# A change to a kernel

A Trainium2 kernel in raw Bass. Each change is traced through the code before it is run; then its result is given, and at the end why.

## The inputs

From the reference program:

~~~python
D_MODEL = 1024
BATCH = 1
SEQ = 512
DEPTH = 1
HEAD_DIM = 64
LRU_WIDTH = D_MODEL // 2
LRU_BLOCKS = 8
LRU_BLOCK_DIM = LRU_WIDTH // LRU_BLOCKS
CONV_WIDTH = 4
LRU_C = 8.0
NSA_HEADS = D_MODEL // 128
NSA_KV_HEADS = 2
NSA_GROUP = NSA_HEADS // NSA_KV_HEADS
NSA_WIDTH = NSA_HEADS * HEAD_DIM
NSA_KV_WIDTH = NSA_KV_HEADS * HEAD_DIM
CMP_LEN = 32
CMP_STRIDE = 16
SLC_LEN = 64
N_SELECT = 16
WINDOW = 512
SLC_Q_CHUNK = 32
FOX_HEADS = D_MODEL // 128
FOX_WIDTH = FOX_HEADS * HEAD_DIM
Q_BLOCK = 128
D_MIX = LRU_WIDTH + NSA_WIDTH + FOX_WIDTH
IN_SPLITS = (LRU_WIDTH, LRU_WIDTH,
             NSA_WIDTH, NSA_KV_WIDTH, NSA_KV_WIDTH, NSA_KV_WIDTH, NSA_KV_WIDTH, NSA_KV_WIDTH, NSA_KV_WIDTH,
             3 * NSA_HEADS, NSA_WIDTH,
             FOX_WIDTH, FOX_WIDTH, FOX_WIDTH, FOX_HEADS, FOX_WIDTH)
D_IN = sum(IN_SPLITS)
IN_OFFSETS = tuple(int(o) for o in np.cumsum(IN_SPLITS)[:-1])
NORM_EPS = 1e-6
NEG_INF = -1e30
FORCE_SCORE = 1e9
def setup_inputs(seed: int = 0) -> dict:
    key = jax.random.key(seed)
    ks = jax.random.split(key, 22)
    f32 = jnp.float32
    def nrm(k, shape, scale):
        return jax.random.normal(k, shape, f32) * scale
    L = DEPTH
    a0 = jax.random.uniform(ks[10], (L, LRU_WIDTH), f32, 0.9, 0.999)
    return {
        'x': nrm(ks[0], (BATCH, SEQ, D_MODEL), 1.0),
        'norm_g': 1.0 + nrm(ks[1], (L, D_MODEL), 0.1),
        'w_in': nrm(ks[2], (L, D_MODEL, D_IN), D_MODEL ** -0.5),
        'w_out': nrm(ks[3], (L, D_MIX, D_MODEL), D_MIX ** -0.5),
        'conv_w': nrm(ks[4], (L, CONV_WIDTH, LRU_WIDTH), CONV_WIDTH ** -0.5),
        'conv_b': nrm(ks[5], (L, LRU_WIDTH), 0.02),
        'lru_wa': nrm(ks[6], (L, LRU_BLOCKS, LRU_BLOCK_DIM, LRU_BLOCK_DIM), LRU_BLOCK_DIM ** -0.5),
        'lru_ba': nrm(ks[7], (L, LRU_WIDTH), 0.1),
        'lru_wx': nrm(ks[8], (L, LRU_BLOCKS, LRU_BLOCK_DIM, LRU_BLOCK_DIM), LRU_BLOCK_DIM ** -0.5),
        'lru_bx': nrm(ks[9], (L, LRU_WIDTH), 0.1),
        'lru_lambda': jnp.log(a0) - jnp.log1p(-a0),
        'nsa_q_g': 1.0 + nrm(ks[11], (L, HEAD_DIM), 0.1),
        'nsa_k_g': 1.0 + nrm(ks[12], (L, 3, HEAD_DIM), 0.1),
        'cmp_pe_k': nrm(ks[13], (L, CMP_LEN, HEAD_DIM), 0.1),
        'cmp_pe_v': nrm(ks[14], (L, CMP_LEN, HEAD_DIM), 0.1),
        'cmp_wk': nrm(ks[15], (L, CMP_LEN, HEAD_DIM, HEAD_DIM), (CMP_LEN * HEAD_DIM) ** -0.5),
        'cmp_wv': nrm(ks[16], (L, CMP_LEN, HEAD_DIM, HEAD_DIM), (CMP_LEN * HEAD_DIM) ** -0.5),
        'nsa_gate_b': nrm(ks[17], (L, 3 * NSA_HEADS), 0.1),
        'fox_q_g': 1.0 + nrm(ks[18], (L, HEAD_DIM), 0.1),
        'fox_k_g': 1.0 + nrm(ks[19], (L, HEAD_DIM), 0.1),
        'fox_f_b': 2.0 + nrm(ks[20], (L, FOX_HEADS), 0.5),
    }
def setup_inputs(seed=0):
    import zlib
    import numpy as np
    out = dict(_drawn_inputs(seed))
    spreads = {}
    factors = {'conv_b': 3.551,
     'lru_ba': 8.0,
     'lru_bx': 8.0,
     'nsa_q_g': 8.0,
     'nsa_k_g': 8.0,
     'cmp_pe_k': 8.0,
     'cmp_pe_v': 3.499,
     'nsa_gate_b': 8.0,
     'fox_q_g': 5.491,
     'fox_k_g': 5.369}
    for name, (base, spread) in spreads.items():
        noise = np.random.default_rng([zlib.crc32(name.encode()), seed]).standard_normal(out[name].shape)
        drawn = base * np.exp(spread * noise) if base else spread * noise
        out[name] = jnp.asarray(drawn.astype(out[name].dtype))
    for name, factor in factors.items():
        out[name] = (out[name] * factor).astype(out[name].dtype)
    return out
~~~

## The kernel

This version passes the check below. Parts that the changes do not touch are left out, as marked.

~~~python
from contextlib import ExitStack
import numpy as np
import concourse.bass as bass
from concourse import mybir
F32 = mybir.dt.float32
F32R = mybir.dt.float32r
BF16 = mybir.dt.bfloat16
ACT = mybir.ActivationFunctionType
ALU = mybir.AluOpType
AX = mybir.AxisListType
P = 128
SEQ, D = 512, 1024
HD = 64
KT = D // P
NT = SEQ // P
LRU_T = 512 // P
# ... lines 17 to 27 left out
CHUNKS = ([("u", j) for j in range(4)] + [("kc", 0), ("vc", 0), ("ks", 0), ("kw", 0)]
          + [("nq", j) for j in range(4)] + [("vn", j) for j in range(3)] + [("zl", j) for j in range(4)]
          + [("fq", j) for j in range(4)] + [("fk", 0), ("vf", 0), ("vf", 1)] + [("fk", j) for j in range(1, 4)]
          + [("vf", 2), ("vf", 3)] + [("zn", j) for j in range(4)] + [("zf", j) for j in range(4)])
N_IN = len(CHUNKS)
N_STREAM = N_IN + ET
AT = {x: c for c, x in enumerate(CHUNKS)}
NSA_NORMED = 6
NORMED = [c for c, (kind, _) in enumerate(CHUNKS) if kind in ("ks", "kw", "nq", "fq", "fk")]
TOKEN_MAJOR = {"vn": 3, "vf": 2}
FG_W = HEADS + 3 * HEADS
VN_W = 2 * KVH * HD + FG_W
VN_P = VN_W // TOKEN_MAJOR["vn"]
NSA_END = AT["zl", 3] + 1
# ... lines 42 to 47 left out
S_RING, P_RING, M_RING, R_RING = 4, 6, 8, 4
KEYS = 3 * P
PT_W = (NT - 1) * KEYS + NT * P
MIDDLE = 3
COLS = {"u": 0, "zl": 512, "nq": 1024, "kc": 1536, "vc": 1664, "ks": 1792, "vs": 1920, "kw": 2048, "vw": 2176,
        "gl": 2304, "zn": 2328, "fq": 2840, "fk": 3352, "vf": 3864, "fl": 4376, "zf": 4384}
CH = {}
_at = 0
for _n, _w in (("norm_g", KT), ("conv_w", CONV * LRU_T), ("conv_b", LRU_T), ("ba", LRU_T), ("bx", 2 * LRU_T),
               ("lam", LRU_T), ("nq_g", 1), ("fq_g", 1), ("ks_g", 1), ("kw_g", 1), ("fk_g", 1), ("kcmp_g", 1),
               ("fg_b", FG_W), ("pe_k", CMP_LEN // 2), ("pe_v", CMP_LEN // 2)):
    CH[_n] = _at
    _at += _w
# ... lines 61 to 68 stand in the diff
POOL_SQUARES, ACT_SQUARES, VECTOR_SQUARES = (0, 1), (2, 3, 4, 5), (6, 7)
X_PARTS = KT // 2
QUARTER = P // NT
WARM_UP = 12
GATES_AT = {("u", 2): 0, ("u", 3): 1, ("kc", 0): 3}
GAIN = {"ks": "ks_g", "kw": "kw_g", "nq": "nq_g", "fq": "fq_g", "fk": "fk_g"}
def program(nc, xT, x_tok, w_in, w_out, chan, const, lru_w, cmp_w, out):
    ctx = ExitStack()
    with ctx:
        def sem(name):
            return ctx.enter_context(nc.semaphore(name))
        def sb(name, shape, dt=F32, where=ctx):
            return where.enter_context(nc.sbuf_tensor(name, shape, dt))
# ... lines 82 to 94 left out
        y_lru = sb("y_lru", [P, LRU_T, SEQ])
# ... lines 96 to 101 left out
        eps1, eps64, one1, half_eps = small[:, 0:1], small[:, 1:2], small[:, 2:3], small[:, 3:5]
        csp = sb("csp", [P, 2, LRU_T])
# ... lines 104 to 116 left out
        v_blocks = sb("v_blocks", [P, KVH, GROUP * HD])
        cmp_stat = sb("cmp_stat", [P, 3, HEADS])
        with ExitStack() as v:
            xh = sb("xh", [P, KT, SEQ], F32R, v)
            xl = sb("xl", [P, KT, SEQ], F32R, v)
            with ExitStack() as m:
                q_nsa = sb("q_nsa", [P, HEADS, SEQ], F32R, m)
                k_nsa = sb("k_nsa", [P, 2 * KVH, 2, SEQ], F32R, m)
                cmp_w_sb = sb("cmp_w_sb", [P, 2, CMP_STRIDE // 2, 2 * HD], F32, m)
                kv_pair = sb("kv_pair", [P, 2, KVH + 1, SEQ], F32, m)
                with ExitStack() as w:
# ... lines 128 to 136 stand in the diff
                    k_cmp_w = sb("k_cmp_w", [HD, KVH, CMP_PAD], F32, w)
                    cmp_late = sb("cmp_late", [HD, KVH + 1, CMP_PAD], F32, w)
                    lru_w_sb = sb("lru_w_sb", [P, 2, LRU_T, HD], F32, w)
                    kv_cm = sb("kv_cm", [P, 2, SEQ], F32, w)
                with ExitStack() as w:
                    v_fox = sb("v_fox", [P, NT, HEADS * HD], F32, w)
                    o_fox = sb("o_fox", [P, HEADS // 2, SEQ], F32, w)
                    probs = sb("probs", [P, P_RING - 2, SEQ], F32, w)
                    with ExitStack() as p:
                        parts_fox = sb("parts_fox", [P, 4, SEQ], F32R, p)
                    pT = sb("pT", [P, 2, 2, PT_W], F32, w)
# ... lines 148 to 169 left out
        wh_ready, wl_ready, w_used = sem("wh_ready"), sem("wl_ready"), sem("w_used")
        xh_ready, xl_ready, x_sq = sem("xh_ready"), sem("xl_ready"), sem("x_sq")
        x_sq_pool, x_sq_act, sel_set, zeros_ready = sem("x_sq_pool"), sem("x_sq_act"), sem("sel_set"), sem("zeros_ready")
        x_sum, rms_seed, rms_ready = sem("x_sum"), sem("rms_seed"), sem("rms_ready")
        rstd_spread, rcol_ready, rstd_ready = sem("rstd_spread"), sem("rcol_ready"), sem("rstd_ready")
        small_consts = sem("small_consts")
        proj_done, proj_read = sem("proj_done"), sem("proj_read")
        pad_ready = sem("pad_ready")
        conv_first, conv_done = sem("conv_first"), sem("conv_done")
        lru_gates, lru_sig, lru_tau = sem("lru_gates"), sem("lru_sig"), sem("lru_tau")
        lam_act, csp_ready = sem("lam_act"), sem("csp_ready")
# ... lines 181 to 186 stand in the diff
        kv_shifted = [sem("kv_shifted_k"), sem("kv_shifted_v")]
        pe_placed, cmp_prod, cmp_moved = sem("pe_placed"), sem("cmp_prod"), sem("cmp_moved")
        cmp_evac, cmp_sq, cmp_mean, cmp_std = sem("cmp_evac"), sem("cmp_sq"), sem("cmp_mean"), sem("cmp_std")
        k_cmp_n, k_cmp_hr, k_cmp_ready = sem("k_cmp_n"), sem("k_cmp_hr"), sem("k_cmp_ready")
        v_cmp_T, v_cmp_ready = sem("v_cmp_T"), sem("v_cmp_ready")
        sq_ready, sq_high, sq_low = sem("sq_ready"), sem("sq_high"), sem("sq_low")
        norm_mean, norm_seed = sem("norm_mean"), sem("norm_seed")
        c_placed, zeros_placed = [sem(f"c_placed{i}") for i in range(HEADS // 2)], sem("zeros_placed")
        q_placed, fox_consts = [sem(f"q_placed{i}") for i in range(HEADS // 2)], sem("fox_consts")
        normed, h_ready, l_ready, stacked = sem("normed"), sem("h_ready"), sem("l_ready"), sem("stacked")
        cmp_s, cmp_shift, cmp_exp, cmp_p = sem("cmp_s"), sem("cmp_shift"), sem("cmp_exp"), sem("cmp_p")
# ... lines 198 to 207 left out
            def link(ins):
                n[0] += 1
                ins.then_inc(s, 1)
                eng().wait_ge(s, n[0])
# ... lines 212 to 214 left out
        def width(c):
            return KT * VN_P if c < N_IN and CHUNKS[c][0] == "vn" else D
        def proj_bank(unit):
            first = max(proj_units(c) for c in (0, NSA_END, FOX_END) if proj_units(c) <= unit)
# ... lines 219 to 225 left out
            return NORMED.index(c)
        def stack_copies(c):
            return 4 * c
        def norm_parts(c):
            return parts_nsa if nth_normed(c) < NSA_NORMED else parts_fox
        tile_sel = o_nsa[:, 0, :].rearrange("p (t q) -> p t q", t=NT)
        rms, rms_sq, rms_w = (work[:, i * P:(i + 1) * P] for i in range(3))
        def x_square(k):
            return o_nsa[:, k + 1, :] if k < NT - 1 else y_lru[:, k - (NT - 1), :] if k < KT - 1 else sq[:, :]
        def wait_x(eng, k):
# ... lines 236 to 241 stand in the diff
            return slice((1 - s) * HD, (1 - s) * HD + 3)
        def query_and_ones(h):
            if h // 2 in Q_SLOT:
                return wl[:, Q_SLOT[h // 2] % HL, h % 2 * SEQ:(h % 2 + 1) * SEQ]
            return q_first[:, h % 2, :]
        def wait_slot(eng, c):
            k = c - HL
            if k >= N_IN:
                eng.wait_ge(w_used, k - N_IN + 1)
            elif k >= 0:
# ... lines 252 to 282 left out
        def split_outputs(e):
            order = [x for i in range(4, 8) for x in older_outputs(i) + ((LRU_T + i - 1,) if i > 4 else ())]
            return (order + [LRU_T + 7]).index(e) + 1
        def z_raw(i):
            return qr[:, i % 2, :] if i < 4 else probs[:, i - 4, :]
# ... lines 288 to 291 left out
        def output_tile(e):
            if e < LRU_T:
                return lambda y: y[:, e, :], y_lru[:, e, :]
            i = e - LRU_T
# ... lines 296 to 307 left out
        def probs_of(u, a, b):
            slot = u % P_RING
            spare = {P_RING - 2: work, P_RING - 1: std}
            return spare[slot][:, a:b] if slot in spare else probs[:, slot, a:b]
# ... lines 312 to 323 left out
        def _(sp):
# ... lines 325 to 331 left out
            def stack(c):
                kind, j = CHUNKS[c]
# ... lines 334 to 337 left out
                for s in range(2):
                    own, other = half_of(s), half_of(1 - s)
                    if kind in ("nq", "fq"):
                        q = (q_nsa if kind == "nq" else q_fox)[:, 2 * j + s, :]
                        copies = ((q[own, :], parts[own, 2, :]), (q[other, :], parts[own, 3, :]))
                    elif kind == "fk":
                        k = k_fox[:, 2 * j + s, :, :]
                        copies = ((k[own, :, :], parts[own, 2:4, :]), (k[other, 0, :], parts[own, 2, :]))
                    else:
                        k = k_nsa[:, s + (KVH if kind == "kw" else 0), :, :]
# ... lines 348 to 350 left out
            def place_queries(i):
                if i == 0:
                    sp.wait_ge(stacked, 16 * stack_copies(nth_normed(AT["fq", 1]) + 1))
# ... lines 354 to 400 left out
            for c in range(4, N_STREAM + 6):
# ... lines 402 to 413 left out
                if k == AT["fq", 2]:
# ... lines 415 to 417 left out
                if k == AT["vf", 3]:
# ... lines 419 to 429 left out
        def _(pool):
# ... lines 431 to 435 left out
            nc.gpsimd.memset(one1, 1.0).then_inc(small_consts, 1)
            nc.gpsimd.memset(ones, 1.0).then_inc(ones_ready, 1)
            nc.gpsimd.memset(mask_row[:, 0:SEQ - P], 0.0)
            for k in POOL_SQUARES:
                wait_x(pool, k)
                nc.gpsimd.tensor_tensor(x_square(k), x_raw[:, k, :], x_raw[:, k, :], ALU.mult).then_inc(x_sq_pool, 1)
# ... lines 442 to 457 left out
            for j in range(LRU_T):
                nc.gpsimd.memset(u_pad[j][:, 0:CONV - 1], 0.0).then_inc(pad_ready, 1)
            def scale_probs(first, last):
                for u in range(first, last):
# ... lines 462 to 465 left out
                    gate = gates[:, t, HEADS + 3 * h + b:HEADS + 3 * h + b + 1] if group == "nsa" else one1
                    nc.gpsimd.tensor_scalar(p, p, rcp[:, q % R_RING, u % 2:u % 2 + 1], gate,
                                            ALU.mult, ALU.mult).then_inc(p_scaled, 1)
# ... lines 469 to 472 left out
        def _(act):
            link = chain(lambda: act, "act_chain")
            def split_ahead(c):
                if c + AHEAD != AT["vn", 2]:
# ... lines 477 to 485 left out
            def rsqrt_seed(x, scale, y, y2, w, rows=P):
                big = scale != 1.0
                link(act.activation(y, x, ACT.Ln, bias=(eps64 if big else eps1)[0:rows, :], scale=scale))
                link(act.activation(y, y, ACT.Exp, scale=-0.5))
                act.activation(y2, y, ACT.Square)
                return act.activation(w, x, ACT.Identity, bias=half_eps[0:rows, int(big):int(big) + 1],
                                      scale=-0.5 * scale)
            def before(c):
                kind, j = CHUNKS[c]
                if kind == "u":
                    act.wait_ge(proj_read, proj_units(c) + 1)
                    if j == 0:
                        act.wait_ge(pad_ready, LRU_T)
                    act.activation(xc[j][:, :], u_pad[j][:, 0:SEQ], ACT.Identity, bias=ch("conv_b", j),
                                   scale=ch("conv_w", j)).then_inc(conv_first, 1)
# ... lines 501 to 508 left out
            def zl_sigmoid(j):
# ... lines 510 to 512 left out
                act.activation(zl_gated(j), y_lru[:, j, :], ACT.Sigmoid).then_inc(zl_sig, 1)
            def lru_sigmoids(j):
# ... lines 515 to 517 left out
                    act.activation(tau[j][:, :], gate_banks(j)[0][:, :], ACT.Sigmoid, bias=ch("ba", j)).then_inc(lru_sig, 1)
                    for b in range(2):
                        own, other = half_of(b), half_of(1 - b)
                        act.activation(ig[j][own, :], gate_banks(j)[1][other, :], ACT.Sigmoid,
                                       bias=ch("bx", 2 * j + b)[other]).then_inc(lru_sig, 1)
                    act.wait_ge(lru_sig, 3 * j + 3)
                    act.activation(tau[j][:, :], tau[j][:, :], ACT.Tanh,
                                   scale=csp[:, 0, j:j + 1]).then_inc(lru_tau, 1)
            def norm_seeds(c):
                kind = CHUNKS[c][0]
                if c in NORMED:
                    n = nth_normed(c)
                    act.wait_ge(norm_mean, n + 1)
                    eighth = kind in ("nq", "fq")
                    if n >= 1:
                        act.wait_ge(normed, n)
                    link(act.activation(std[:, :], norm_bank(n), ACT.Ln, bias=eps64 if eighth else eps1,
                                        scale=64.0 if eighth else 1.0))
                    link(act.activation(std[:, :], std[:, :], ACT.Exp, scale=-0.5))
                    act.activation(work[:, :], std[:, :], ACT.Square).then_inc(norm_seed, 1)
            def norm_high(c):
                kind, j = CHUNKS[c]
                if c in NORMED:
                    n = nth_normed(c)
                    act.wait_ge(normed, n + 1)
                    if n >= 1:
                        act.wait_ge(stacked, 16 * stack_copies(n))
                    act.activation(norm_parts(c)[:, 2, :], qr[:, n % 2, :], ACT.Copy).then_inc(h_ready, 1)
            def lru_roots(js):
# ... lines 547 to 559 stand in the diff
                    act.wait_ge(cmp_evac, 1)
                act.activation(cmp_late[:, :, :], half_windows(i)[HD:P], ACT.Copy).then_inc(cmp_moved, 1)
            def read_tokens(c, first, last):
                kind, j = CHUNKS[c]
                if kind not in TOKEN_MAJOR or j % TOKEN_MAJOR[kind]:
                    return
# ... lines 566 to 572 stand in the diff
                    act.wait_ge(proj_done, unit + 1)
                    dst = v_nsa[:, t, :] if kind == "vn" else v_fox[:, t, j * P:(j + 2) * P]
                    act.activation(dst, proj_bank(unit)[:, 0:VN_W if kind == "vn" else 2 * P], ACT.Copy,
                                   scale=rstd_col[:, t:t + 1]).then_inc(proj_read, 1)
            def gate_exps():
                act.wait_ge(fg_sum, 1)
                act.activation(gates[:, :, HEADS:], fg[:, :, HEADS:], ACT.Exp, scale=-1.0).then_inc(fg_act, 1)
                act.activation(gates[:, :, 0:HEADS], fg[:, :, 0:HEADS], ACT.Abs).then_inc(fg_act, 1)
                act.wait_ge(fg_act, 2)
                link(act.activation(gates[:, :, 0:HEADS], gates[:, :, 0:HEADS], ACT.Exp, scale=-1.0))
                act.activation(gates[:, :, 0:HEADS], gates[:, :, 0:HEADS], ACT.Ln, bias=one1).then_inc(fg_act, 1)
            def zeros_and_ones():
# ... lines 585 to 589 left out
                for h in range(2):
                    act.wait_ge(fox_consts, h + 1)
                    rows = const_rows(h)
                    act.activation(query_and_ones(h)[rows, :], one1[rows, :].broadcast_to([3, SEQ]),
# ... lines 594 to 606 left out
            def z_gate(c):
                i = c - FIRST_Z
                act.wait_ge(proj_read, proj_units(c) + 1)
                if i == 0:
                    act.wait_ge(zl_done, LRU_T)
# ... lines 612 to 616 left out
            def older_high(i):
                for e in older_outputs(i):
                    dst, src = output_tile(e)
                    if e >= LRU_T:
                        act.wait_ge(y_ready, e - LRU_T + 1)
                    act.activation(dst(yh), src, ACT.Copy).then_inc(yh_ready, 1)
            def fox_high(i):
                act.wait_ge(y_ready, i + 1)
                act.activation(yh[:, LRU_T + i, :], z_raw(i), ACT.Copy).then_inc(yh_ready, 1)
            def unit_exp(u):
# ... lines 627 to 635 left out
                act.activation(probs_of(u, 0, n), SCORE[u % S_RING][:, 0:n], ACT.Exp, scale=-1.0,
                               bias=negmax[:, u % M_RING:u % M_RING + 1],
# ... lines 638 to 654 left out
            def high_x(k):
                wait_x(act, k)
                act.activation(xh[:, k, :], x_raw[:, k, :], ACT.Copy, scale=ch("norm_g", k)).then_inc(xh_ready, 1)
# ... lines 658 to 666 left out
            lam = chn[:, CH["lam"]:CH["lam"] + LRU_T]
            link(act.activation(csp[:, 1, :], lam, ACT.Abs))
            link(act.activation(csp[:, 1, :], csp[:, 1, :], ACT.Exp, scale=-1.0))
            act.activation(csp[:, 1, :], csp[:, 1, :], ACT.Ln, bias=one1).then_inc(lam_act, 1)
            act.wait_ge(x_sum, 1)
            link(act.activation(rms, MEAN[:, 0:P], ACT.Ln, bias=eps1, scale=1.0 / D))
            link(act.activation(rms, rms, ACT.Exp, scale=-0.5))
            act.activation(rms_sq, rms, ACT.Square)
            act.activation(rms_w, MEAN[:, 0:P], ACT.Identity, bias=half_eps[:, 0:1],
                           scale=-0.5 / D).then_inc(rms_seed, 1)
            for c in range(NSA_END):
                if c in (AT["vn", 1], AT["vn", 2]):
                    continue
                if CHUNKS[c][0] == "zl":
# ... lines 681 to 686 left out
                    act.activation(p, p, ACT.Exp).then_inc(cmp_exp, 1)
# ... lines 688 to 691 left out
                if c == AT["nq", 0]:
                    cmp_move(0)
                if c == AT["nq", 2]:
                    cmp_move(1)
                if c == AT["vn", 0]:
# ... lines 697 to 712 left out
                if c == AT["ks", 0]:
# ... lines 714 to 726 left out
                if c + AHEAD == AT["vn", 1]:
                    split(AT["vn", 2])
                if c == AT["kc", 0]:
                    lru_sigmoids(2)
                if c == AT["vc", 0]:
                    lru_sigmoids(3)
                    lru_roots(range(LRU_T - 1))
# ... lines 734 to 736 left out
                if c == AT["nq", 0]:
                    act.wait_ge(cmp_evac, 1)
                    act.activation(k_cmp_sq[:, :, :], k_cmp[:, :, :], ACT.Square).then_inc(cmp_sq, 1)
                if c == AT["nq", 2]:
# ... lines 741 to 744 left out
            for c in range(NSA_END, FOX_END):
# ... lines 746 to 752 left out
                if c == AT["vf", 0]:
                    lru_roots((LRU_T - 1,))
                    lru_inverses((LRU_T - 1,))
                if c == AT["fk", 1]:
# ... lines 757 to 759 left out
                if c == AT["vf", 3]:
                    zl_sigmoid(LRU_T - 1)
# ... lines 762 to 778 left out
        def _(dve):
# ... lines 780 to 782 left out
            def evac(c):
                kind, j = CHUNKS[c]
# ... lines 785 to 788 left out
                if kind == "u":
                    dst = u_pad[j][:, CONV - 1:]
                elif kind == "zl":
                    dst = y_lru[:, j, :]
                elif kind in ("kc", "vc"):
                    dst = kv_cm[:, 0 if kind == "kc" else 1, :]
                elif kind in ("zn", "zf"):
# ... lines 796 to 808 left out
                dve.tensor_tensor(dst, proj_bank(unit)[:, :], rstd_bc[:, :], ALU.mult).then_inc(proj_read, 1)
            def before(c):
                kind, j = CHUNKS[c]
                if kind in TOKEN_MAJOR:
                    return
                evac(c)
                if kind == "u":
                    for k in range(1, CONV):
                        if k == 1:
                            dve.wait_ge(conv_first, j + 1)
                        ins = dve.scalar_tensor_tensor(xc[j][:, :], u_pad[j][:, k:k + SEQ],
                                                       ch("conv_w", k * LRU_T + j), xc[j][:, :], ALU.mult, ALU.add)
# ... lines 821 to 823 left out
                            ins.then_inc(conv_done, 1)
            def split_low(c):
                if c >= N_STREAM:
                    return
                dve.wait_ge(wh_ready, c + 1)
                cols = slice(0, width(c))
                dve.tensor_tensor(wl[:, c % HL, cols], raw[:, c % RAW, cols], wh[:, c % HL, cols].bitcast(F32),
                                  ALU.subtract).then_inc(wl_ready, 1)
            def zl_gate(j):
                dve.wait_ge(zl_sig, j + 1)
                dve.tensor_tensor(y_lru[:, j, :], y_lru[:, j, :], zl_gated(j), ALU.mult).then_inc(zl_done, 1)
# ... lines 835 to 841 stand in the diff
                    dve.wait_ge(norm_seed, n + 1)
                    scale = 64.0 if CHUNKS[c][0] in ("nq", "fq") else 1.0
                    link(dve.scalar_tensor_tensor(work[:, :], norm_bank(n), EPS, work[:, :], ALU.add, ALU.mult))
                    link(dve.scalar_tensor_tensor(std[:, :], work[:, :], -3.0 / scale, std[:, :], ALU.add, ALU.mult))
            def norm(c):
                if c in NORMED:
                    n = nth_normed(c)
                    dve.scalar_tensor_tensor(qr[:, n % 2, :], qr[:, n % 2, :], ch(GAIN[CHUNKS[c][0]]), std[:, :],
                                             ALU.mult, ALU.mult).then_inc(normed, 1)
            def low_parts(c):
                if c in NORMED:
# ... lines 853 to 855 left out
                    dve.tensor_tensor(parts[:, 3, :], qr[:, n % 2, :], parts[:, 2, :].bitcast(F32),
                                      ALU.subtract).then_inc(l_ready, 1)
            def square_low(c):
                if c in NORMED:
                    parts = norm_parts(c)
                    dve.wait_ge(sq_high, nth_normed(c) + 1)
                    dve.tensor_tensor(parts[:, 1, :], sq[:, :], parts[:, 0, :].bitcast(F32),
                                      ALU.subtract).then_inc(sq_low, 1)
            def gate_sums():
                dve.wait_ge(proj_read, proj_units(AT["vn", 2]))
                bias = chn[:, CH["fg_b"]:CH["fg_b"] + FG_W].unsqueeze(1).broadcast_to([P, NT, FG_W])
                dve.tensor_tensor(fg[:, :, :], fg, bias, ALU.add).then_inc(fg_sum, 1)
            def branch_gates():
                dve.wait_ge(fg_act, 1)
                link(dve.tensor_scalar(gates[:, :, HEADS:], gates[:, :, HEADS:], 1.0, None, ALU.add))
                dve.reciprocal(gates[:, :, HEADS:], gates[:, :, HEADS:]).then_inc(gates_ready, 1)
                dve.wait_ge(gates_ready, 1)
            def log_sigmoid():
# ... lines 874 to 876 left out
                dve.tensor_tensor(gates[:, :, 0:HEADS], f, gates[:, :, 0:HEADS], ALU.subtract).then_inc(log_ready, 1)
            def forget_gates():
# ... lines 879 to 882 left out
                link(dve.memset(one, 1.0))
                link(dve.tensor_tensor_scan(b, one, log_f, 0.0, ALU.mult, ALU.subtract))
                link(dve.tensor_copy(c_rows[0:HEADS, :], b))
                link(dve.tensor_tensor(b, b, c_rows[0:HEADS, :].bitcast(F32), ALU.subtract))
                link(dve.tensor_copy(mid, b))
                link(dve.tensor_tensor(b, b, mid.bitcast(F32), ALU.subtract))
                dve.tensor_copy(c_rows[32:32 + HEADS, :], mid.bitcast(F32))
                dve.tensor_copy(c_rows[64:64 + HEADS, :], b).then_inc(c_ready, 1)
            def gate_input(j):
                dve.wait_ge(lru_sig, 3 * j + 3)
                dve.tensor_tensor(ig[j][:, :], ig[j][:, :], xc[j][:, :], ALU.mult).then_inc(lru_ix, 1)
# ... lines 894 to 912 stand in the diff
            def cmp_out(i):
                dve.wait_ge(cmp_moved, i + 1)
                dve.wait_ge(small_consts, 2)
                early, late, pe_sum = half_windows(i)[0:HD], cmp_late[:, :, :], cmp_late[:, KVH, 0:1]
                link(dve.tensor_tensor(pe_sum, early[:, KVH, 0:1], late[:, KVH, 1:2], ALU.add))
                dve.scalar_tensor_tensor((k_cmp if i == 0 else v_cmp)[:, :, 0:N_CMP], early[:, 0:KVH, 0:N_CMP], pe_sum,
                                         late[:, 0:KVH, 1:N_CMP + 1], ALU.add, ALU.add).then_inc(cmp_evac, 1)
            def v_cmp_blocks():
                dve.wait_ge(v_cmp_T, 1)
                for r in range(GROUP):
                    dve.tensor_copy(v_blocks[32 * r:32 * r + 32, :, r * HD:(r + 1) * HD],
# ... lines 924 to 931 left out
            def cmp_norm():
                dve.wait_ge(cmp_std, 1)
                kc, ks, ky, kw = (x[:, :, :].rearrange("p g n -> p (g n)") for x in (k_cmp, k_cmp_sq, k_cmp_y, k_cmp_w))
                link(dve.tensor_tensor(ks, ks, kw, ALU.mult))
                link(dve.scalar_tensor_tensor(ky, ks, 1.5, ky, ALU.add, ALU.mult))
                dve.scalar_tensor_tensor(kc, kc, ch("kcmp_g")[0:HD], ky, ALU.mult, ALU.mult).then_inc(k_cmp_n, 1)
            def cmp_low():
                dve.wait_ge(k_cmp_hr, 2)
                for half in (slice(0, HD), slice(HD, P)):
                    dve.tensor_tensor(k_cmp_l[half], k_cmp[:, :, :], k_cmp_h[0:HD].bitcast(F32),
                                      ALU.subtract).then_inc(k_cmp_ready, 1)
            def cmp_probs(t):
# ... lines 944 to 952 left out
                link(dve.tensor_tensor(p3, s4[:, :, 1, :], mask.unsqueeze(1).broadcast_to([P, HEADS, CMP_PAD]),
                                       ALU.add))
                link(dve.tensor_tensor(p3, p3, s4[:, :, 0, :], ALU.add))
                link(dve.tensor_reduce(mx, p3, AX.X, ALU.max))
                dve.tensor_tensor(p3, p3, mx.unsqueeze(2).broadcast_to([P, HEADS, CMP_PAD]),
                                  ALU.subtract).then_inc(cmp_shift, 1)
                if t == 0:
                    split_low(AT["zl", 1])
                    branch_gates()
                    v_cmp_blocks()
                if t == 1:
                    cmp_transposed(0)
# ... lines 965 to 971 stand in the diff
                link(dve.tensor_tensor(rc, rc, gates[:, t, HEADS::3], ALU.mult))
                dve.tensor_tensor(p3, p3, rc.unsqueeze(2).broadcast_to([P, HEADS, CMP_PAD]),
                                  ALU.mult).then_inc(cmp_p, 1)
            def gated_chunk(t):
                cmp_probs(t)
                if t == 2:
                    split_low(AT["zl", 3])
                if t == 3:
                    zl_gate(2)
                evac(AT["zl", t])
# ... lines 982 to 985 left out
                if t == 2:
                    split_low(NSA_END)
            def z_times_o(c):
# ... lines 989 to 992 left out
                link(dve.tensor_tensor(z, z, z_gated(i), ALU.mult))
                if i < 4:
                    dve.tensor_tensor(o_nsa[:, i, :], z, o_nsa[:, i, :], ALU.mult).then_inc(y_ready, 1)
                else:
                    dve.tensor_tensor(z, z, o_fox[:, i - 4, :], ALU.mult).then_inc(y_ready, 1)
            def older_low(i):
                for e in older_outputs(i):
                    dst, src = output_tile(e)
                    dve.wait_ge(yh_ready, split_outputs(e))
                    dve.tensor_tensor(dst(yl), src, dst(yh).bitcast(F32), ALU.subtract).then_inc(yl_ready, 1)
            def fox_low(i):
                dve.wait_ge(yh_ready, split_outputs(LRU_T + i))
                dve.tensor_tensor(yl[:, LRU_T + i, :], z_raw(i), yh[:, LRU_T + i, :].bitcast(F32),
                                  ALU.subtract).then_inc(yl_ready, 1)
            def finish_pair(w):
# ... lines 1008 to 1012 left out
                if group == "nsa":
                    if i == 0:
                        dve.wait_ge(cmp_o_read, NT)
                    dve.tensor_tensor(o_nsa[:, i, :], o, o_nsa[:, i, :], ALU.add).then_inc(pair_done, 1)
                else:
                    dve.tensor_copy(o_fox[:, i, :], o).then_inc(pair_done, 1)
            def attention(first, last):
                for s, inside in steps(first, last):
                    if inside(s) is not None:
# ... lines 1022 to 1026 left out
                        dve.tensor_tensor_reduce(scores, scores, mask_row[:, SEQ - n:], scale=-1.0, scalar=3.0e38,
                                                 op0=ALU.add, op1=ALU.min,
# ... lines 1029 to 1038 left out
                        wait_pT_buffer(dve, u)
                        dve.tensor_copy(pT_of(u), PT[u % PTB][:, 0:n]).then_inc(pT_dve, 1)
                    u = inside(s - 1)
                    if u is not None and u % 2:
                        q = u // 2
                        dve.wait_ge(p_ready, u + 1)
                        if q >= R_RING:
                            dve.wait_ge(p_scaled, 2 * (q - R_RING) + 2)
                        dve.reciprocal(rcp[:, q % R_RING, :], rsum[:, q % R_RING, :]).then_inc(rcp_ready, 1)
                    if first == 0 and s == last + T_LAG:
                        split_low(NSA_END + 1)
# ... lines 1050 to 1056 stand in the diff
            def low_x(k):
                dve.wait_ge(xh_ready, k + 1)
                dve.scalar_tensor_tensor(xl[:, k, :], x_raw[:, k, :], ch("norm_g", k), xh[:, k, :].bitcast(F32),
                                         ALU.mult, ALU.subtract).then_inc(xl_ready, 1)
            dve.wait_ge(chan_loaded, 16)
            low_x(0)
            low_x(1)
            split_low(0)
            for k in range(2, KT):
                wait_x(dve, k)
                low_x(k)
            split_low(1)
            for k in VECTOR_SQUARES:
                dve.tensor_tensor(x_square(k), x_raw[:, k, :], x_raw[:, k, :], ALU.mult).then_inc(x_sq, 1)
            split_low(2)
            dve.wait_ge(lam_act, 1)
            lam = chn[:, CH["lam"]:CH["lam"] + LRU_T]
            link(dve.tensor_scalar(csp[:, 0, :], lam, -1.0, 0.0, ALU.mult, ALU.max))
            link(dve.tensor_tensor(csp[:, 0, :], csp[:, 0, :], csp[:, 1, :], ALU.add))
            dve.tensor_scalar(csp[:, 0, :], csp[:, 0, :], 4.0, None, ALU.mult).then_inc(csp_ready, 1)
            for first, n, scale in (("nq_g", 2, 64.0), ("ks_g", 3, 1.0)):
                g = chn[:, CH[first]:CH[first] + n]
                link(dve.tensor_scalar(g, g, -0.5 * scale, None, ALU.mult))
            dve.wait_ge(rms_seed, 1)
            link(dve.tensor_tensor(rms_w, rms_sq, rms_w, ALU.mult))
            dve.scalar_tensor_tensor(rms, rms_w, 1.5, rms, ALU.add, ALU.mult).then_inc(rms_ready, 1)
# ... lines 1083 to 1089 left out
            for c in range(NSA_END):
# ... lines 1091 to 1094 left out
                if c == AT["nq", 0]:
                    cmp_out(0)
                if c == AT["nq", 2]:
                    cmp_out(1)
                if c == AT["vn", 0]:
# ... lines 1100 to 1104 left out
                    lru_tails(c)
                    gate_sums()
                    continue
                if CHUNKS[c][0] == "vn":
                    continue
                if c == AT["kc", 0]:
                    split_low(c + AHEAD)
                    attention_tables()
                    gate_input(0)
                    gate_input(1)
                    continue
                if c == AT["vc", 0]:
                    split_low(c + AHEAD)
# ... lines 1118 to 1123 stand in the diff
                    norm_root(c - 1)
                square_low(c)
                if c >= 1:
                    norm(c - 1)
                if c + AHEAD != AT["vn", 2]:
                    split_low(c + AHEAD)
                if c >= 1:
                    low_parts(c - 1)
                if c + AHEAD == AT["vn", 1]:
                    split_low(AT["vn", 2])
                if c == AT["nq", 3]:
                    cmp_norm()
                lru_tails(c)
            attention(0, NSA_UNITS)
            for c in range(NSA_END, FOX_END):
# ... lines 1139 to 1157 stand in the diff
                    lru_output(LRU_T - 1)
                if c == FIRST_Z + 1:
                    forget_gates()
                if c == FOX_END - 2:
                    split_low(c + AHEAD)
                if CHUNKS[c][0] == "zn" and c < FOX_END - 2:
                    z_times_o(c)
                if c == NSA_END or CHUNKS[c][0] == "zn" and c < FOX_END - 2:
                    split_low(c + AHEAD)
            attention(NSA_UNITS, UNITS)
            dve.wait_ge(s_ready, UNITS)
# ... lines 1169 to 1181 left out
            for n, t in enumerate(OUT_ORDER):
                for half in range(2):
                    dve.wait_ge(out_sum, 2 * n + half + 1)
                    cols = slice(half * 512, (half + 1) * 512)
                    dve.tensor_tensor(y_out[:, t, cols], bank[2 * t + half][:, :], x_res[:, t, cols],
                                      ALU.add).then_inc(out_ready, 1)
        @block.tensor
        def _(pe):
            def project(c):
                kind, j = CHUNKS[c]
                slot = c % HL
                if kind in TOKEN_MAJOR:
                    n = TOKEN_MAJOR[kind]
                    if j % n:
                        return
                    pe.wait_ge(wl_ready, c + n)
                    hi, lo = (w[:, slot:slot + n, 0:width(c)].rearrange("p s (k c) -> p k s c", k=KT) for w in (wh, wl))
                    for t in range(NT):
                        unit = proj_units(c) + t
                        wait_bank(pe, unit)
                        dst = proj_bank(unit)[:, 0:n * width(c) // KT].rearrange("p (s c) -> p s c", s=n)
                        toks = slice(t * P, (t + 1) * P)
                        for k in range(KT):
                            pe.matmul(dst, xh[:, k, toks], hi[:, k], start=(k == 0), stop=False)
# ... lines 1206 to 1212 stand in the diff
                wait_bank(pe, unit)
                dst = proj_bank(unit)[:, :]
                if c == 0:
                    first_chunk(dst)
                    return
                if c == 1:
                    second_chunk(dst)
                    return
                pe.wait_ge(wl_ready, c + 1)
                for k in range(KT):
                    if k == KT // 2 and c == AT["kc", 0]:
# ... lines 1224 to 1296 left out
            def gates_of(j):
# ... lines 1298 to 1302 left out
                for i in range(2):
                    for b in range(2):
                        own, dst = half_of(b), half_of(b if i == 0 else 1 - b)
                        mm = pe.matmul(gate_banks(j)[i][dst, :], lru_w_sb[own, i, j, :], xc[j][own, :],
# ... lines 1307 to 1349 left out
            def unit_scores(u):
# ... lines 1351 to 1357 left out
                if u in (2, NSA_UNITS + 2):
                    pe.wait_ge(proj_read, proj_units(NSA_END if u == 2 else FOX_END) - 1)
                if u in (3, NSA_UNITS + 3):
                    pe.wait_ge(proj_read, proj_units(NSA_END if u == 3 else FOX_END))
# ... lines 1362 to 1378 left out
            def pair_values(w, tiles):
                group, i, b = pairs[w]
                o = out_of(w)
                if 0 in tiles:
# ... lines 1383 to 1389 left out
                for j in tiles:
# ... lines 1391 to 1396 left out
            def attention(first, last):
                for s, inside in steps(first, last):
                    if s == last + T_LAG:
                        project(NSA_END if last == NSA_UNITS else FOX_END)
# ... lines 1401 to 1412 left out
            for c in range(NSA_END):
# ... lines 1414 to 1416 left out
                if c == AT["kw", 0]:
                    pe.wait_ge(lru_sig, 3 * LRU_T)
                    compress(0)
                if c == AT["nq", 1]:
# ... lines 1421 to 1425 left out
                if c == AT["nq", 3]:
# ... lines 1427 to 1441 left out
            for c in range(NSA_END, FOX_END):
                if c == NSA_END + 2:
                    wait_pT(pe, NSA_UNITS - 1)
                if c > NSA_END:
                    project(c)
                if c == AT["fk", 0]:
# ... lines 1448 to 1482 left out
def pack(x, norm_g, w_in, w_out, conv_w, conv_b, lru_wa, lru_ba, lru_wx, lru_bx, lru_lambda, nsa_q_g, nsa_k_g,
# ... lines 1484 to 1487 left out
    for c, (kind, j) in enumerate(CHUNKS):
        if kind == "vn":
# ... lines 1490 to 1494 left out
        o = COLS[kind] + j * P
# ... lines 1496 to 1501 left out
    put("conv_w", conv_w[0].reshape(CONV * LRU_T, P).T)
    for name, a in (("conv_b", conv_b), ("ba", lru_ba), ("lam", lru_lambda)):
        put(name, a[0].reshape(LRU_T, P).T)
    put("bx", np.tile(lru_bx[0].reshape(2 * LRU_T, HD).T, (2, 1)))
# ... lines 1506 to 1511 left out
    lru = np.stack([a[0].reshape(LRU_T, 2, HD, HD).transpose(1, 2, 0, 3).reshape(P, LRU_T, HD)
# ... lines 1513 to 1534 left out
def kernel(**inputs):
# ... lines 1536 to 1539 left out
    for name, a in pack(**{k: np.asarray(v) for k, v in inputs.items()}).items():
        a = np.ascontiguousarray(a)
        arrays[f"in_{name}"] = a
        args.append(nc.dram_tensor(f"in_{name}", a.shape, mybir.dt.from_np(a.dtype), kind="ExternalInput").ap())
    y = nc.dram_tensor("out_y", (SEQ, D), F32, kind="ExternalOutput").ap()
# ... lines 1545 to 1547 left out
~~~

## The check

Each version is built for the chip and then run in the instruction-level simulator with its race detector on. The run must end, and the outputs must be finite and agree with the reference within bounds. A version can fail by a data race, a semaphore race, a deadlock, NaN or inf, wrong values, a read of memory that it has not written, or a refusal by the build. The simulator fills memory that was never written with NaN and refuses most reads of bytes that still belong to an earlier tile. The race detector takes semaphore waits and drains, with what follows from them, as order. Queue order serves between TensorE's matmuls and transposes, except in the row-tile case below; on another engine it does not order a compute instruction's write after an earlier compute instruction's read, whatever the distance. It also counts as data races, when nothing orders them, two engines on one PSUM bank and 32-partition quadrant, reads included; two matmuls from different row tiles of one tiling mode into one bank and quadrant; and two Pool instructions in which different Q7 cores both read or both write the same 16 partitions, the cores being counted from each operand's start partition. A wait on an engine's compute instruction covers its earlier compute instructions. Most reads of SBUF or PSUM bytes last written under another tensor's name are refused, padding included.

## Change 1, to the kernel above

~~~diff
--- before.py
+++ after.py
@@ -61,8 +61,8 @@
 CH_W = _at
 IDENT, BLOCK, CAUSAL, CMPMASK, CONST_W = 0, P, 2 * P, 3 * P, 3 * P + NT * CMP_PAD
 FIRST_Z = AT["zn", 0]
-TAIL_AT = {AT["ks", 0]: ((0, 0), (0, 1), (0, 2)), AT["kw", 0]: ((1, 0),), AT["nq", 0]: ((1, 1),), AT["nq", 1]: ((1, 2),),
-           AT["vf", 2]: ((3, 0), (3, 1), (3, 2))}
+TAIL_AT = {AT["ks", 0]: ((0, 0), (0, 1)), AT["vn", 0]: ((0, 2),), AT["fq", 0]: ((1, 2), (2, 0)), AT["fq", 1]: ((2, 1),),
+           AT["vf", 0]: ((2, 2),), AT["vf", 2]: ((3, 0), (3, 1), (3, 2))}
 OUT_ORDER = (2, 1, 0, 3)
 Q_SLOT = {1: N_IN - 2, 2: N_IN - 1}
 STACK_LAG = 6
@@ -128,9 +128,11 @@
                     x_raw = sb("x_raw", [P, KT, SEQ], F32, w)
                 with ExitStack() as w:
                     u_pad, xc, tau, ig = ([None] * LRU_T for _ in range(4))
-                    for j in (2, 3, 0, 1):
-                        for name, tiles in (("xc", xc), ("tau", tau), ("ig", ig)):
-                            tiles[j] = sb(f"{name}{j}", [P, SEQ], F32, w)
+                    for name, tiles, j in (("xc", xc, 1), ("tau", tau, 1), ("ig", ig, 1), ("tau", tau, 2), ("xc", xc, 2),
+                                           ("ig", ig, 2), ("tau", tau, 3), ("ig", ig, 3), ("xc", xc, 3), ("xc", xc, 0),
+                                           ("tau", tau, 0), ("ig", ig, 0)):
+                        tiles[j] = sb(f"{name}{j}", [P, SEQ], F32, w)
+                    for j in range(LRU_T):
                         u_pad[j] = sb(f"u_pad{j}", [P, SEQ + CONV - 1], F32, w)
                     k_cmp_sq = sb("k_cmp_sq", [HD, KVH, CMP_PAD], F32, w)
                     k_cmp_y = sb("k_cmp_y", [HD, KVH, CMP_PAD], F32, w)
@@ -181,6 +183,7 @@
         zl_sig, zl_done = sem("zl_sig"), sem("zl_done")
         ones_ready = sem("ones_ready")
         lru_sqrt, lru_seed = sem("lru_sqrt"), sem("lru_seed")
+        lru_decay = sem("lru_decay")
         lru_ix, lru_ixs, lru_h, lru_out = sem("lru_ix"), sem("lru_ixs"), sem("lru_h"), sem("lru_out")
         fg_sum, fg_act, gates_ready = sem("fg_sum"), sem("fg_act"), sem("gates_ready")
         log_ready, log_T, log_placed, c_ready = sem("log_ready"), sem("log_T"), sem("log_placed"), sem("c_ready")
@@ -236,6 +239,12 @@
             eng.wait_ge(x_loaded[k * X_PARTS // KT], 16)
         def gate_banks(j):
             return (MEAN, NORM_W) if j % 2 else (AUX_A, AUX_B)
+        def lru_root(j):
+            return probs[:, j, :] if j == LRU_T - 1 else u_pad[j][:, 0:SEQ]
+        def lru_inverse(j):
+            return probs[:, 0, :] if j == LRU_T - 1 else xc[j][:, :]
+        def lru_state(j):
+            return probs[:, j, :] if j > 0 else u_pad[j][:, 0:SEQ]
         def half_of(s):
             return slice(s * HD, (s + 1) * HD)
         def const_rows(s):
@@ -547,13 +556,14 @@
                 act.wait_ge(lru_tau, max(js) + 1)
                 act.wait_ge(conv_done, max(js) + 1)
                 for j in js:
-                    act.activation(u_pad[j][:, 0:SEQ], tau[j][:, :], ACT.Sqrt, scale=4.0).then_inc(lru_sqrt, 1)
+                    act.activation(lru_root(j), tau[j][:, :], ACT.Sqrt, scale=4.0).then_inc(lru_sqrt, 1)
                 act.preload_act_table_set("natural_log_exp_and_others")
             def lru_inverses(js):
                 for j in js:
                     act.wait_ge(lru_ix, j + 1)
-                    link(act.activation(xc[j][:, :], tau[j][:, :], ACT.Ln, bias=one1))
-                    act.activation(xc[j][:, :], xc[j][:, :], ACT.Exp, scale=-1.0).then_inc(lru_seed, 1)
+                    d = lru_inverse(j)
+                    link(act.activation(d, tau[j][:, :], ACT.Ln, bias=one1))
+                    act.activation(d, d, ACT.Exp, scale=-1.0).then_inc(lru_seed, 1)
             def cmp_move(i):
                 act.wait_ge(cmp_prod, i + 1)
                 if i == 1:
@@ -566,7 +576,7 @@
                 for t in range(first, last):
                     unit = proj_units(c) + t
                     if t == 0 and kind == "vf" and j == 0:
-                        act.wait_ge(lru_out, LRU_T - 1)
+                        act.wait_ge(lru_decay, LRU_T - 1)
                     if t == 0:
                         act.wait_ge(proj_read, unit)
                         act.wait_ge(rcol_ready, 1)
@@ -835,7 +845,7 @@
             def lru_output(j):
                 dve.wait_ge(zl_done, j + 1)
                 dve.wait_ge(lru_h, j + 1)
-                dve.tensor_tensor(y_lru[:, j, :], y_lru[:, j, :], u_pad[j][:, 0:SEQ], ALU.mult).then_inc(lru_out, 1)
+                dve.tensor_tensor(y_lru[:, j, :], y_lru[:, j, :], lru_state(j), ALU.mult).then_inc(lru_out, 1)
             def norm_root(c):
                 if c in NORMED:
                     n = nth_normed(c)
@@ -894,19 +904,20 @@
             def scale_input(j):
                 dve.wait_ge(lru_ix, j + 1)
                 dve.wait_ge(lru_sqrt, j + 1)
-                dve.tensor_tensor(ig[j][:, :], ig[j][:, :], u_pad[j][:, 0:SEQ], ALU.mult).then_inc(lru_ixs, 1)
+                dve.tensor_tensor(ig[j][:, :], ig[j][:, :], lru_root(j), ALU.mult).then_inc(lru_ixs, 1)
             def lru_tail(j, part):
-                t, h, g, d = tau[j][:, :], u_pad[j][:, 0:SEQ], ig[j][:, :], xc[j][:, :]
+                t, h, g, d = tau[j][:, :], lru_state(j), ig[j][:, :], lru_inverse(j)
                 if part == 0:
                     dve.wait_ge(lru_seed, j + 1)
                     dve.wait_ge(lru_ixs, j + 1)
                     link(dve.scalar_tensor_tensor(h, t, 1.0, d, ALU.add, ALU.mult))
                     link(dve.scalar_tensor_tensor(d, h, 2.0, d, ALU.subtract, ALU.mult))
                 elif part == 1:
-                    link(dve.scalar_tensor_tensor(t, t, 1.0, d, ALU.subtract, ALU.mult))
                     link(dve.scalar_tensor_tensor(g, g, -1.0, d, ALU.mult, ALU.mult))
+                    dve.scalar_tensor_tensor(d, t, 1.0, d, ALU.subtract, ALU.mult).then_inc(lru_decay, 1)
+                    dve.wait_ge(lru_decay, j + 1)
                 else:
-                    dve.tensor_tensor_scan(h, t, g, 0.0, ALU.mult, ALU.add).then_inc(lru_h, 1)
+                    dve.tensor_tensor_scan(h, d, g, 0.0, ALU.mult, ALU.add).then_inc(lru_h, 1)
             def lru_tails(c):
                 for j, part in TAIL_AT.get(c, ()):
                     lru_tail(j, part)
@@ -965,7 +976,8 @@
                     split_low(AT["zl", 2])
                 if t >= 2:
                     zl_gate(t - 2)
-                    lru_output(t - 2)
+                if t == 2:
+                    lru_output(0)
                 dve.wait_ge(cmp_exp, t + 1)
                 link(dve.tensor_reduce(sm, p3, AX.X, ALU.add))
                 link(dve.reciprocal(rc, sm))
@@ -1050,7 +1062,8 @@
                     if s == last + T_LAG:
                         split_low((NSA_END if first == 0 else FOX_END) - 1 + AHEAD)
                     if first == 0 and s == last + T_LAG:
-                        lru_tail(2, 0)
+                        lru_tail(1, 0)
+                        lru_tail(1, 1)
                     v = values_step(first, last, s - 1)
                     if v is not None and NT - 1 in v[1]:
                         finish_pair(v[0])
@@ -1118,6 +1131,7 @@
                     gate_input(2)
                     for j in range(LRU_T - 1):
                         scale_input(j)
+                    gate_input(LRU_T - 1)
                     lru_tails(c)
                     continue
                 if c >= 1:
@@ -1139,19 +1153,18 @@
                 before(c)
                 norm_root(c - 1)
                 if c == NSA_END:
-                    lru_tail(2, 1)
-                    lru_tail(2, 2)
+                    lru_tails(c)
                 square_low(c)
                 norm(c - 1)
                 if NSA_END < c < FOX_END - 2 and CHUNKS[c][0] != "zn":
                     split_low(c + AHEAD)
                 low_parts(c - 1)
-                if c == AT["fk", 0]:
-                    gate_input(LRU_T - 1)
                 if c == AT["vf", 1]:
                     scale_input(LRU_T - 1)
-                lru_tails(c)
-                if c == AT["fq", 2]:
+                if c > NSA_END:
+                    lru_tails(c)
+                if c == AT["vf", 1]:
+                    lru_output(1)
                     lru_output(2)
                 if c == AT["vf", 3]:
                     zl_gate(LRU_T - 1)
@@ -1206,7 +1219,7 @@
                             pe.matmul(dst, xh[:, k, toks], lo[:, k], start=False, stop=False)
                             mm = pe.matmul(dst, xl[:, k, toks], hi[:, k], start=False, stop=(k == KT - 1))
                         mm.then_inc(proj_done, 1)
-                        if t == 0:
+                        if t == (kind == "vf"):
                             head_mean(c - 1)
                     return
                 unit = proj_units(c)
~~~

### Trace

1. The diff, in order.
- `TAIL_AT` reschedules the LRU tail parts.
- The LRU scope is reordered: xc, tau and ig first, then the four `u_pad` tiles.
- `lru_decay` is added. `lru_root`, `lru_inverse` and `lru_state` choose `u_pad`, `xc` or `probs`.
- ACT's roots and inverses use these names. `read_tokens` waits on `lru_decay` instead of `lru_out`.
- DVE's output, scale and tail use these names, and the decay lands in `d`.
- `lru_output(1)` leaves `cmp_probs`. Tail (1,0),(1,1) runs at the end of NSA attention.
- `gate_input(3)` moves to vc. `lru_output(1)` and `lru_output(2)` move to vf 1.
- PE runs `head_mean` at t == 1 for vf.

2. Byte map from the scope base, 2048 B per tile: xc1 0, tau1 2048, ig1 4096, tau2 6144, xc2 8192, ig2 10240, tau3 12288, ig3 14336, xc3 16384, xc0 18432, tau0 20480, ig0 22528, `u_pad` from 24576. The next scope puts `v_fox` (4·8·64·4 = 8192 B) at 0, `o_fox` at 8192, `probs` (4 slots) at 16384, and `parts_fox` and `pT` at 24576. So `v_fox` covers xc1, tau1, ig1, tau2. `o_fox` covers xc2, ig2, tau3, ig3. Probs 0..3 cover xc3, xc0, tau0, ig0. The set of tiles is unchanged, so there is no growth.

3. `x_raw` (16384 B) now lies under the first eight tiles. Could ACT's first write of xc1 meet a reader of `x_raw[0]`? That write follows `act.wait_ge(proj_read, proj_units(c) + 1)`. DVE's evacuation multiplies by `rstd_bc`, which derives from the sum of all squares (Pool, ACT, DVE) and comes after DVE's `low_x` calls. Those reads precede it. The `u_pad` tiles, which Pool pads early, are now outside `x_raw`.

4. What must survive NSA attention, which writes `probs` and `pT`? xc3 does not: its last read is `gate_input(3)`, now at vc. Does its wait `lru_sig` >= 12 hang? The preceding `scale_input` loop already waits for `lru_sqrt` 3. ACT issues those roots after `lru_sigmoids(3)`, so 12 has been reached. `lru_ix` still counts 1,2,3,4 in order. tau3 and ig3 sit under `o_fox`, unused in NSA.

5. j = 0: parts 0 and 1 at ks 0, scan at vn 0 into `u_pad[0]`, output at t == 2. The vn 0 branch calls `lru_tails(c)`. All reads of xc0 and ig0 come before DVE's first attention scores. `unit_exp` takes `negmax` from those, so ACT's overwrite of probs 1 is later. The same chain covers `pT` over `u_pad[0]`.

6. j = 1: xc1, tau1 and ig1 lie in the unused `v_fox` range. At `s == last + T_LAG` part 0 writes probs 1. With eight heads, four tiles and two branches there would be 64 units; unit 61 would hold slot 1. Could PE still be transposing it? By T_LAG's evident use as the transpose lag, every NSA transpose is issued before this step. DVE has also passed its `tensor_copy(pT_of(u), PT[...])` waits for its last units. The exact lags and the ACT/DVE share are left out. A DVE copy of any unit from 61 on covers it, since PE completes matmuls in order. The condition `s == last + T_LAG` shows that this is the attention tail. Pool's scaling precedes those transposes.

7. Part 1: g is computed from d and linked, then `d = (t - 1) * d` increments `lru_decay` and is waited at j+1. Only then does the scan read d and g. Increments come in order: ks 0 gives 1, attention's end gives 2, fq 1 gives 3, vf 2 gives 4. No other writer exists and no count is ambiguous. Algebraically the decay formerly put in tau is the same value, now in `d`. g used the unmodified d before and still does, because it moved ahead.

8. `NSA_END` is fq 0. `lru_tails(c)` runs once there, and the later call is guarded by `c > NSA_END`. Order: (1,2),(2,0) at fq 0, (2,1) at fq 1, (2,2) at vf 0, outputs 1 and 2 at vf 1. `lru_h` therefore climbs 2 then 3 before both outputs, and `zl_done` is already 3.

9. ACT writes `v_fox` after `lru_decay` >= 3. The covered bytes are xc1 and ig1 (read by the scan at fq 0, an earlier DVE instruction) and tau1 and tau2 (last read by the decay operations). A wait on DVE's later instruction covers the earlier ones. xc2 and ig2, which scan (2,2) still needs, are outside `v_fox`.

10. j = 3: ACT writes the root to probs 3 and the inverse to probs 0 at vf 0. Earlier `probs` readers belong to NSA units, whose transposes precede several projections that ACT has by then waited for. Names match: DVE reads the root as `probs`. `scale_input(3)` at vf 1 waits `lru_sqrt` 4. Tail (3,0) overwrites probs 3 after `lru_ixs` 4. Line numbering places `lru_output(3)` next to `zl_gate(3)` at vf 3, before any zf value or Fox exponential reuses the slots.

11. The dropped `lru_out` wait also ordered ACT's later reads of y_lru 0..2 in `older_high`. Is another wait present? `z_gate` at i == 0 waits `zl_done` >= 4. DVE signals that at vf 3, after outputs 1 and 2 at vf 1. Those are covered. The output-3 wait is not altered.

12. PE: `t == (kind == "vf")` gives t 0 for vn and 1 for vf. Could vf's t = 1 need ACT's read that itself waits for `norm_mean`? If the projection ring has at least two banks, t = 1 only reuses a bank read for an earlier chunk, which DVE evacuated before `square_low`. PE then reaches `head_mean`, and ACT's seeds follow. No cycle appears. The ring size is left out.

13. Operands: all new accesses are fp32 SBUF on full partitions, so DVE and ACT forms stay legal. The locations of `zl_gated` and the forget-gate scratch are left out; nothing printed puts them in a moved tile.

14. No fault follows from the printed lines. The riskiest new access is DVE's write to probs 1 at the end of NSA attention, closed by its preceding waits for transposed probabilities. Next is ACT's `v_fox` write, closed by `act.wait_ge(lru_decay, LRU_T - 1)`. The forecast is a pass, with doubt left for omitted lags and scratch locations.

Verdict before the run: it passes the check (chance of passing: 77 in 100).

### Result

The version passed the check.

## Why change 1 passed

A near version failed with a data race:

~~~text
RaceCondition: Single-core race (core 0)
WRITE(v_fox) without proper synchronization with prior op READ(tau2) which is DVE instruction #414, but this WRITE is only synchronized with DVE instructions through #411.
Prior Instruction I-2459 : DVE TensorScalarPtr out=[dt.float32@probs_set+1024:[[2048, 128], [1, 512]]] in=[dt.float32@tau2_set:[[512, 128], [1, 512]], 0, dt.float32@ig2_set:[[512, 128], [1, 512]]] op0=AluOpType.mult reverse0=False op1=AluOpType.add reverse1=False apply_transpose=False is_tensor_scalar_addr=False is_scalar_tensor_tensor=True is_tensor_tensor_scan=True negate_second_output=False  update:S[lru_h]++1
[cut]
~~~

From that version to this one:

~~~diff
--- before.py
+++ after.py
@@ -914,9 +914,9 @@
                     link(dve.scalar_tensor_tensor(d, h, 2.0, d, ALU.subtract, ALU.mult))
                 elif part == 1:
-                    link(dve.scalar_tensor_tensor(t, t, 1.0, d, ALU.subtract, ALU.mult))
-                    dve.scalar_tensor_tensor(g, g, -1.0, d, ALU.mult, ALU.mult).then_inc(lru_decay, 1)
+                    link(dve.scalar_tensor_tensor(g, g, -1.0, d, ALU.mult, ALU.mult))
+                    dve.scalar_tensor_tensor(d, t, 1.0, d, ALU.subtract, ALU.mult).then_inc(lru_decay, 1)
                     dve.wait_ge(lru_decay, j + 1)
                 else:
-                    dve.tensor_tensor_scan(h, t, g, 0.0, ALU.mult, ALU.add).then_inc(lru_h, 1)
+                    dve.tensor_tensor_scan(h, d, g, 0.0, ALU.mult, ALU.add).then_inc(lru_h, 1)
             def lru_tails(c):
                 for j, part in TAIL_AT.get(c, ()):
@@ -1220,5 +1220,5 @@
                             mm = pe.matmul(dst, xl[:, k, toks], hi[:, k], start=False, stop=(k == KT - 1))
                         mm.then_inc(proj_done, 1)
-                        if t == 1:
+                        if t == (kind == "vf"):
                             head_mean(c - 1)
                     return
~~~

The weak point is `v_fox`, whose 8192 B lie over xc1, tau1, ig1 and tau2. ACT begins to fill it in `read_tokens` at vf 0 (the other half of its columns comes at vf 2) after `act.wait_ge(lru_decay, LRU_T - 1)`, that is, after the decay of j = 2 issued at fq 1. The scan (2,2) is issued only at vf 0, after that increment, so the wait does not cover it.

In this version the scan reads `d` and `g`: xc2 and ig2, which lie under `o_fox`, outside `v_fox`. The last read of tau2 is `dve.scalar_tensor_tensor(d, t, 1.0, d, ALU.subtract, ALU.mult).then_inc(lru_decay, 1)`, the very instruction the wait names.

The near version wrote the decay back into `t` and scanned `t`. Its message names a DVE scan with tau2 and ig2 as inputs and an increment of `lru_h`, numbered #414, against a WRITE of `v_fox` synchronized with DVE only through #411. Moving the decay to `d` removes that late read; computing `g` first keeps its factor `d` intact. The deciding rule, that a wait covers only the awaited instruction and earlier ones, comes from the check's description and the message.

The other differing hunk moves `head_mean` to t 0 for vn; the message does not touch it.

The trace in hindsight. Steps 2, 7 and 9 decided it: the byte map, `g` before `d`, and the scan's inputs outside `v_fox`. Recounted, `v_fox` ends at 8192, where xc2 begins; `lru_decay` reaches 3 at fq 1.

Step 6 rested on left-out lags ("By T_LAG's evident use as the transpose lag"), step 10 on line numbering for `lru_output(3)`, step 12 on an unseen ring size, and step 13 on unseen scratch locations. The pass settles these doubts for the simulator only; a chip run is not run.

To carry over. When a wait is moved from a chain's final result to an earlier step so that memory can be reused sooner, list every operand read or written after that step and check that none lies under the reused bytes.
